# A change to a kernel

A Trainium2 kernel in raw Bass. Each change is traced through the code before it is run; then its result is given, and at the end why.

## The inputs

From the reference program:

~~~python
D_MODEL = 1024
BATCH = 1
SEQ = 256
DEPTH = 1
CHUNK = 64
N_LEFT_CHUNKS = 8
BAND = (N_LEFT_CHUNKS + 1) * CHUNK
D_MIX = D_MODEL
D_ATTN = D_MIX // 2
HEAD_DIM = 64
N_HEADS = D_ATTN // HEAD_DIM
D_POOL = D_MIX - D_ATTN
POOL_WINDOWS = (2, 4, 8, 16)
N_POOL_GROUPS = len(POOL_WINDOWS)
POOL_GROUP_DIM = D_POOL // N_POOL_GROUPS
REL_CLIP = 128
N_REL = 2 * REL_CLIP + 1
D_FF = 2816
D_IN = 3 * D_ATTN + D_POOL
EPS = 1e-6
NEG_INF = -1e30
DEPTH_2 = 2
N_MIXERS = 4
BLOCK_Q = 128
LN_EPS = 1e-5
RMS_EPS = 1e-6
DN_ALPHA = (2 * DEPTH_2) ** 0.25
DN_BETA = (8 * DEPTH_2) ** -0.25
ROPE_THETA = 500000.0
ROPE_FRACTION = 4
FOX_HEADS = 8
FOX_HEAD_DIM = D_MODEL // FOX_HEADS
DSA_HEADS = 8
DSA_HEAD_DIM = D_MODEL // DSA_HEADS
DSA_ROPE_DIM = DSA_HEAD_DIM // ROPE_FRACTION
DSA_NOPE_DIM = DSA_HEAD_DIM - DSA_ROPE_DIM
DSA_KV_RANK = 128
IDX_HEADS = 8
IDX_DIM = 64
IDX_ROPE_DIM = IDX_DIM // ROPE_FRACTION
TOPK_MAX = 256
RWKV_HEAD_DIM = 64
RWKV_HEADS = D_MODEL // RWKV_HEAD_DIM
def setup_inputs(seed=0):
    out = dict(first_inputs(seed))
    for name, value in second_inputs(seed + 1).items():
        if name != "x":
            out[name + "_2"] = value
    return out
def setup_inputs(seed=0):
    import zlib
    import numpy as np
    out = dict(_drawn_inputs(seed))
    spreads = {}
    factors = {'q_norm': 5.716, 'k_norm': 6.284, 'dsa_kv_norm_g_2': 8.0}
    for name, (base, spread) in spreads.items():
        noise = np.random.default_rng([zlib.crc32(name.encode()), seed]).standard_normal(out[name].shape)
        drawn = base * np.exp(spread * noise) if base else spread * noise
        out[name] = jnp.asarray(drawn.astype(out[name].dtype))
    for name, factor in factors.items():
        out[name] = (out[name] * factor).astype(out[name].dtype)
    return out
~~~

## The kernel

This version passes the check below. Parts that the changes do not touch are left out, as marked.

~~~python
from contextlib import ExitStack
import concourse.bass as bass
from concourse import mybir
F32 = mybir.dt.float32
F32R = mybir.dt.float32r
ALU = mybir.AluOpType
ACT = mybir.ActivationFunctionType
AX_X = mybir.AxisListType.X
P = 128
S = 256
NT = S // P
D = 1024
KD = D // P
FF = 2816
# ... lines 15 to 19 left out
LOWEST = -3e38
HALF = KD // 2
NG = FF // P
SLOT = 2048
RING = 4
ND = FF // (2 * P)
C_GU = [0, 0]
C_DN = [0, 0]
C_GU[0] = 0
C_DN[0] = C_GU[0] + NG
C_WIN = C_DN[0] + ND
C_WOUT = C_WIN + 8
C_GU[1] = C_WOUT + 4
C_DN[1] = C_GU[1] + NG
C_FG = C_DN[1] + ND
C_FQK = C_FG + 4
C_FV = C_FQK + 8
C_FO = C_FV + 4
C_DM = C_FO + 4
C_DQI = C_DM + 1
C_DG = C_DQI + 2
C_DQR = C_DG + 4
# ... lines 42 to 48 stand in the diff
H2, DH2 = 8, 128
H3, ROPE, NOPE, RANK = 8, 32, 96, 128
HI, DI, IROPE = 8, 64, 16
# ... lines 52 to 59 left out
SM_GQ, SM_GK, SM_PS, SM_BF, SM_SIGN, SM_REST, SM_EPS_RMS, SM_EPS_LN, SM_GAIN, SM_N = 0, 1, 2, 6, 7, 8, 14, 15, 16, 48
# ... lines 61 to 65 left out
def build(nc, a, out):
    ctx = ExitStack()
    with ctx:
        def sb(name, shape, dt=F32):
            return ctx.enter_context(nc.sbuf_tensor(name, shape, dt))
        def sem(name):
            return ctx.enter_context(nc.semaphore(name))
        raw = sb("raw", [P, RING, SLOT])
        whi = sb("whi", [P, RING, SLOT], F32R)
# ... lines 75 to 82 stand in the diff
        gains = sb("gains", [P, 4, D])
        par = sb("par", [P, PA_N])
        work = sb("work", [P, 7700])
        eye = sb("eye", [P, EY_N])
        cst = sb("cst", [P, CS_N])
        sm = sb("sm", [P, SM_N])
        st = sb("st", [P, 128])
        wf = sb("wf", [P, KD * 2 * H2])
        wfh = sb("wfh", [P, KD * 2 * H2], F32R)
        wfl = sb("wfl", [P, KD * 2 * H2], F32R)
        ps = ctx.enter_context(nc.psum_tensor("ps", [P, 8, BANK], F32))
# ... lines 94 to 97 left out
        eps_rms = sm[:, SM_EPS_RMS:SM_EPS_RMS + 1]
# ... lines 99 to 109 left out
        cnt = st[:, 98:100]
        zero, table, neg_mean = st[:, 120:121], st[:, 121:122], st[:, 122:123]
        def view(mem, at, n, shape=None, /, **kw):
# ... lines 113 to 120 stand in the diff
        x_sq, x_sq_sum = XN[:, 0, 0:2 * S], XN[:, 0, 2 * S:4 * S]
        idle = XN[:, 1, 0:P]
        qkn = XN[:, :, :].rearrange("p t (n c) -> p n t c", n=2)
# ... lines 124 to 136 left out
        q2t = view(work, 0, 2048, "p (h s) -> p h s", h=H2)
        k2t = view(work, 2048, 2048, "p (h s) -> p h s", h=H2)
# ... lines 139 to 142 left out
        F2 = 2 * H2
        hot = hth[0:F2, 0:2, :].rearrange("p a (h q) -> p (a h) q", q=P)
        ncum_hi, ncum_parts = htl[0:F2, 0, 0:S], htl[0:F2, 1, 0:S]
# ... lines 146 to 151 stand in the diff
        olt = view(work, 4 * SPAN, 2 * S, "p (b s) -> p b s", b=2)
        qi_sb = view(work, 2048, 1024, "p (t c) -> p t c", t=NT)
        qit = view(work, 3072, 1024, "p (k s) -> p k s", k=4)
# ... lines 155 to 184 left out
        x_sq_ready, x_sq_summed, row_rms = sem("x_sq_ready"), sem("x_sq_summed"), sem("row_rms")
# ... lines 186 to 189 left out
        hi_ready, lo_ready, chunk_used = sem("hi_ready"), sem("lo_ready"), sem("chunk_used")
# ... lines 191 to 195 left out
        gate_scaled, gu_read, silu_done, h_done = sem("gate_scaled"), sem("gu_read"), sem("silu_done"), sem("h_done")
# ... lines 197 to 204 left out
        at_psum, at_hi, at_lo = sem("at_psum"), sem("at_hi"), sem("at_lo")
        y_psum_t, y_hi, y_lo = sem("y_psum_t"), sem("y_hi"), sem("y_lo")
        f_psum, f_order, f_neg, f_exp, f_ln, f_log, cum_ready, cum_hi, cum_lo = (
            sem(n) for n in ("f_psum", "f_order", "f_neg", "f_exp", "f_ln", "f_log", "cum_ready", "cum_hi", "cum_lo"))
        hot_ready, diag_ready, row_psum, row_ready = sem("hot_ready"), sem("diag_ready"), sem("row_psum"), sem("row_ready")
        gate_ready = sem("gate_ready")
        qk2_ready, v2_act, v2_dve = sem("qk2_ready"), sem("v2_act"), sem("v2_dve")
# ... lines 212 to 216 left out
        qn_ready, lat_psum, lat_ready = sem("qn_ready"), sem("lat_psum"), sem("lat_ready")
        ktr_psum, kit_ready, krt_ready = sem("ktr_psum"), sem("kit_ready"), sem("krt_ready")
        qit_psum, qit_ready, qrt_psum, qrt_ready = sem("qit_psum"), sem("qit_ready"), sem("qrt_psum"), sem("qrt_ready")
# ... lines 220 to 226 stand in the diff
        WI_SCALE = DI ** -0.5 * HI ** -0.5
        block = ctx.enter_context(nc.Block())
        @block.sync
        def _(sp):
            def chunk(c, src):
                if c >= RING:
                    sp.wait_ge(lo_ready, c - RING + 1)
                n = src.shape[-1]
                sp.dma_start(raw[:, c % RING, 0:n], src).then_inc(raw_landed[c % RING], 16)
            def gate_up(f, blocks):
                with sp.Fori(*blocks) as j:
                    for i in range(4):
                        slot = (C_GU[f] + i) % RING
                        sp.wait_ge(lo_ready, C_GU[f] + i - RING + 1 + 4 * j)
                        sp.dma_start(raw[:, slot, :], a[f"gu{f}"][bass.ds(4 * j + i, 1)].rearrange("o p n -> p (o n)")).then_inc(raw_landed[slot], 16)
            sp.dma_start(sm[:, :], a["sm"]).then_inc(sm_landed, 16)
            for i, (k, n) in enumerate(PIECES):
                sp.dma_start(x_turned[:, k:k + n, :], a["xt"][:, k:k + n, :]).then_inc(xt_landed[i], 16)
                cols = slice(k * S, (k + n) * S)
                for c in range(2):
                    sp.dma_start(raw[:, c, cols], a["gu0"][c][:, cols]).then_inc(part_landed[2 * i + c] if k + n < KD else raw_landed[c], 16)
            for i in range(2):
                cols = slice(i * D, (i + 1) * D)
                sp.dma_start(raw[:, 2, cols], a["gu0"][2][:, cols]).then_inc(part_landed[N_PARTS] if i < 1 else raw_landed[2], 16)
            chunk(3, a["gu0"][3])
            gate_up(0, (1, 3))
            sp.dma_start(X[:, :, :], a["x"]).then_inc(x_landed, 16)
            sp.dma_start(cst[:, :], a["cst"]).then_inc(cst_landed, 16)
            sp.dma_start(par[:, :], a["par1"]).then_inc(par_landed, 16)
            sp.dma_start(wf[:, :], a["wf"]).then_inc(wf_landed, 16)
# ... lines 257 to 267 left out
            for i in range(4):
                sp.dma_start(gains[:, i, :], a["gains"][i]).then_inc(gains_landed, 16)
            gate_up(1, (1, 5))
            for i in range(20, NG):
                chunk(C_GU[1] + i, a["gu1"][i])
            for i in range(ND):
                chunk(C_DN[1] + i, a["dn1"][i])
            sp.wait_ge(resid_done, 8)
            sp.dma_start(par[:, 0:PB_LOADED], a["par2"]).then_inc(par2_landed, 16)
            for i in range(4):
                chunk(C_FG + i, a["fg"][i])
            for i in range(8):
                chunk(C_FQK + i, a["fqk"][i])
# ... lines 281 to 285 left out
            sp.wait_ge(x2_ready, 2)
            sp.dma_start(gains[:, 0, :], a["gains"][4]).then_inc(gain4_landed, 16)
# ... lines 288 to 293 left out
                chunk(C_DQN + i, a["dqn"][i])
            for i in range(4):
                chunk(C_DO + i, a["do"][i])
# ... lines 297 to 311 stand in the diff
            def turn_input(n, t, half):
                for k in range(half * HALF, (half + 1) * HALF):
                    m = pe.transpose(ps[:, k, t * P:(t + 1) * P], X[:, t, k * P:(k + 1) * P], ident)
                    if t == NT - 1:
                        m.then_inc(xt_psum, 1)
            def turn_half(n, half):
                for t in range(NT):
                    turn_input(n, t, half)
# ... lines 320 to 324 left out
            def by_tokens(c, k0, kn, cols, banks, first, last, ready=None, end=None):
                wh, wl = take(c)
                def product(k, t):
                    return three(ps[:, banks[t], 0:cols],
                                 xth[:, k0 + k, t * P:(t + 1) * P], xtl[:, k0 + k, t * P:(t + 1) * P],
                                 wh[:, k * cols:(k + 1) * cols], wl[:, k * cols:(k + 1) * cols],
                                 first and k == 0, last and k == kn - 1)
# ... lines 332 to 344 left out
                m.then_inc(chunk_used, 1)
            def squares_to_row(bank):
                pe.wait_ge(eye_landed, 16)
                pe.wait_ge(x_sq_summed, 4)
                for k in range(2):
                    m = pe.matmul(ps[:, bank, 0:S], ones, x_sq_sum[:, k * S:(k + 1) * S], start=k == 0, stop=k == 1)
                m.then_inc(row_psum, 1)
            def rstd_to_row(i, bank, diagonal):
                pe.wait_ge(diag_ready, 2 * i)
                for t in range(NT):
                    m = pe.matmul(ps[:, bank, t * P:(t + 1) * P], ones, diagonal[:, t, :], start=True, stop=True)
                m.then_inc(row_psum, 1)
# ... lines 357 to 363 left out
            def end_sums(c0, between=None):
                for t in range(NT):
                    for nb in range(2):
                        wh, wl = take(c0 + nb)
                        for k in range(HALF):
                            if between and t == 1 and nb == 1 and k == 2:
                                between()
                            m = three(ps[:, 2 * nb + t, :],
                                      xth[:, HALF + k, t * P:(t + 1) * P], xtl[:, HALF + k, t * P:(t + 1) * P],
                                      wh[:, k * BANK:(k + 1) * BANK], wl[:, k * BANK:(k + 1) * BANK], False, k == HALF - 1)
                        m.then_inc(chunk_used if t else acc_part, 1)
            def first_product(n, k):
                if k == HALF - 1:
                    rest_of_input(n)
                input_ready(n, k, 2)
# ... lines 379 to 401 stand in the diff
                                rest_of_input(n)
                        if in_halves and u == 0 and k % HALF == 0:
                            if k == 0:
                                pe.wait_ge(part_lo, N_PARTS + 1)
# ... lines 406 to 412 stand in the diff
                        for k in range(k0, k0 + kn):
                            input_ready(n, k)
                            for c in range(2):
                                if k == k0:
                                    if i < len(PIECES) - 1:
                                        pe.wait_ge(part_lo, 2 * i + c + 1)
                                    else:
# ... lines 420 to 436 stand in the diff
                for i in range(2):
                    gate_and_up(5, i)
                def down(g, t, nb):
                    c = C_DN[f] + g
                    wh, wl = whi[:, c % RING, :], wlo[:, c % RING, :]
                    for k in range(2):
                        col = (k * NT + t) * P
                        w = slice(k * D + nb * BANK, k * D + (nb + 1) * BANK)
                        m = three(ps[:, DOWN + 2 * nb + t, :],
# ... lines 446 to 451 stand in the diff
                    if g < ND - 1:
                        for t in range(NT):
                            for nb in range(2):
                                m = down(g, t, nb)
                        m.then_inc(chunk_used, 1)
# ... lines 457 to 462 left out
                down(ND - 1, 1, 1).then_inc(chunk_used, 1)
            def turn_probs(i, h, bank):
                src = [probs1, probs2, probs3][i]
                pe.wait_ge(exp_done[i], 2 * h + 2)
                for b in range(3):
                    m = pe.transpose(ps[:, bank, b * P:(b + 1) * P], src[:, h % 2, b * P:(b + 1) * P], ident)
                m.then_inc(pt_psum[i], 1)
            pe.wait_ge(zeros_ready, 1)
            for _ in range(9):
                pe.matmul(ps[:, DOWN + 3, 0:P], idle, idle, start=True, stop=True)
            ffn(0, 0)
            for nb in range(3):
                for half in range(2):
                    by_tokens(C_WIN + 2 * nb + half, half * HALF, HALF, BANK, [2 * nb, 2 * nb + 1], half == 0, half == 1,
# ... lines 477 to 485 left out
            def u_step(k):
                wh, wl = take(C_WIN + 6 + k // HALF)
# ... lines 488 to 490 left out
                if k % HALF == HALF - 1:
                    m.then_inc(chunk_used, 1)
            def scores1(h):
# ... lines 494 to 499 left out
                at = DH1 * (h % 2)
# ... lines 501 to 543 left out
            def attention_out(nb, p):
                wh, wl = take(C_WOUT + nb)
                for k in (2 * p, 2 * p + 1):
                    w = slice(k * BANK, (k + 1) * BANK)
                    for t in range(NT):
                        m = three(ps[:, 4 + 2 * nb + t, :], a1h[:, k, t * P:(t + 1) * P], a1l[:, k, t * P:(t + 1) * P], wh[:, w], wl[:, w], k == 0, False)
                if p:
                    m.then_inc(chunk_used, 1)
# ... lines 552 to 554 left out
            pe.wait_ge(at_lo, 1)
# ... lines 556 to 565 left out
            pe.wait_ge(at_lo, 2)
# ... lines 567 to 571 left out
            ffn(1, 2)
            for nb in range(2):
                for half in range(2):
# ... lines 575 to 600 stand in the diff
                    pe.wait_ge(qk2_ready, 2 * H2)
                    pe.wait_ge(hot_ready, 1)
                    pe.wait_ge(cum_lo, 1)
                if h >= 2:
                    pe.wait_ge(neg_ready[1], 2 * (h - 1))
                for t in range(NT):
                    o = ps[:, h % 2, COL[t]:COL[t] + KEYS[t]]
                    pe.matmul(o, q2t[:, h, t * P:(t + 1) * P], k2t[:, h, 0:KEYS[t]], start=True, stop=False)
# ... lines 609 to 611 left out
            for i in range(3):
                if i == 2:
                    pe.wait_ge(qk2_ready, 2 * H2)
# ... lines 615 to 620 left out
            def last_probs2(k):
                if k % 2 == 0:
                    pe.wait_ge(at_lo, 3 + k // 2)
# ... lines 624 to 658 left out
            def one_tile(c, k0, kn, cols, bank, t, first, last, middle=None):
                wh, wl = take(c)
# ... lines 661 to 675 left out
            def nope(p):
                wh, wl = take(C_DQN + p)
# ... lines 678 to 686 left out
            def index(h):
                if h >= 2:
                    pe.wait_ge(relu_ready, 2 * (h - 1))
                at = DI * (h % 2)
# ... lines 691 to 725 left out
            wh, wl = take(C_DQR)
# ... lines 727 to 764 left out
            def scores3(h):
# ... lines 766 to 771 left out
                at = ROPE * (h % 4)
# ... lines 773 to 822 left out
            pe.wait_ge(at_lo, 10)
            end_sums(C_DO + 2)
        @block.scalar
        def _(act):
            def hi(c):
# ... lines 828 to 831 left out
                if c >= RING:
                    act.wait_ge(chunk_used, c - RING + 1)
                act.activation(whi[:, c % RING, 0:n], raw[:, c % RING, 0:n], ACT.Copy).then_inc(hi_ready, 1)
            def load_table(f):
                act.activation(table, zero, f)
            def norm(r):
                act.wait_ge(resid_done, 4 * r)
                for t in range(NT):
                    act.activation(XN[:, t, :], X[:, t, :], ACT.Square, accum_out=ss[:, t:t + 1]).then_inc(sumsq_ready, 1)
                act.wait_ge(sumsq_ready, 2 * r)
                act.activation(rms, ss, ACT.Sqrt, bias=eps_rms, scale=1.0 / D).then_inc(rms_ready, 1)
            def input_hi(n, k0, kn=HALF):
                for k in range(k0, k0 + kn):
# ... lines 845 to 850 left out
                    act.activation(xth[:, k, :], src, ACT.Copy, scale=gain).then_inc(xt_hi, 1)
            def row(i, bank, dst):
                act.wait_ge(row_psum, i + 1)
                act.activation(dst, ps[:, bank, 0:S], ACT.Copy).then_inc(row_ready, 1)
# ... lines 855 to 861 stand in the diff
                    act.wait_ge(h_done, NG * f + 2 * g + 2)
# ... lines 863 to 884 stand in the diff
                        silu(j, i)
# ... lines 886 to 891 stand in the diff
                    if g + HTS < ND:
                        hidden_hi(g + HTS)
                    hi(C_DN[f] + g + RING)
# ... lines 895 to 898 left out
            def exps(i, h):
                buf = [probs1, probs2, probs3][i]
                for t in range(NT):
                    act.wait_ge(neg_ready[i], 2 * h + t + 1)
                    p = buf[:, h % 2, COL[t]:COL[t] + KEYS[t]]
                    act.activation(p, p, ACT.Exp, bias=nmax[:, h, t:t + 1], scale=-1.0, accum_out=sums[:, h, t:t + 1]).then_inc(exp_done[i], 1)
# ... lines 905 to 911 stand in the diff
            act.wait_ge(zeros_ready, 2)
            load_table(ACT.Sqrt)
# ... lines 914 to 919 left out
            part_high(2, slice(0, D), N_PARTS)
            part_high(2, slice(D, 2 * D), None)
# ... lines 922 to 926 left out
            for nb in range(3):
                hi(C_WIN + 2 * nb + RING)
                if nb < 2:
                    act.wait_ge(chunk_used, C_WIN + 2 * nb + 2)
                    for t in range(NT):
                        act.activation(sq[:, nb, t, :], ps[:, 2 * nb + t, :], ACT.Square, scale=rstd[:, t:t + 1]).then_inc(qk_sq, 1)
                if nb == 1:
                    for n in range(2):
                        act.wait_ge(qk_ss, 2 * n + 2)
                        act.activation(qkss[:, n, :, :], qkss[:, n, :, :], ACT.Sqrt, bias=eps_rms, scale=1.0 / DH1).then_inc(qk_rms, 1)
# ... lines 937 to 939 left out
            act.wait_ge(chunk_used, C_WIN + 6)
            for t in range(NT):
                act.activation(v1[:, t, :], ps[:, 4 + t, :], ACT.Copy, scale=rstd[:, t:t + 1]).then_inc(v1_ready, 1)
            for b in range(2):
                act.wait_ge(qk1_psum, 3 + b)
                act.activation(k1t[:, 2 * b:2 * b + 2, :].rearrange("p k s -> p (k s)"), ps[:, 6 + b, :], ACT.Copy,
                               scale=sm[:, SM_GK:SM_GK + 1]).then_inc(k1_ready, 1)
            hi(C_WIN + 5 + RING)
            for h in range(H1):
# ... lines 949 to 951 left out
                if h == 6:
                    act.wait_ge(chunk_used, C_WIN + 8)
                    for t in range(NT):
                        act.activation(u_sb[:, t, :], ps[:, 2 + t, :], ACT.Copy, scale=rstd[:, t:t + 1]).then_inc(u_ready, 1)
            attn_hi(0, [0], 0, a1h)
            act.wait_ge(d_psum, 2)
            act.activation(d_t[:, 2:4, :].rearrange("p g s -> p (g s)"), ps[:, 3, :], ACT.Copy).then_inc(d_act, 1)
            hi(C_WIN + 7 + RING)
            for g in range(4):
                act.wait_ge(y_psum, g // 2 + 1)
                act.activation(xth[:, 4 + g, :], ps[:, 2 + g // 2, (g % 2) * S:(g % 2) * S + S], ACT.Copy,
                               scale=sm[:, SM_PS + g:SM_PS + g + 1]).then_inc(p_hi, 1)
# ... lines 964 to 970 left out
            act.activation(wfh[:, :], wf[:, :], ACT.Copy).then_inc(wf_hi, 1)
# ... lines 972 to 975 left out
            for nb in range(2):
                hi(C_FG + 2 * nb + RING)
                hi(C_FG + 2 * nb + 1 + RING)
# ... lines 979 to 985 stand in the diff
            act.activation(fe, fe, ACT.Ln, bias=1.0).then_inc(f_ln, 1)
            load_table(ACT.Exp)
            for h in range(H2):
# ... lines 989 to 994 stand in the diff
            act.activation(v2[:, 0, 0:BANK], ps[:, 2, :], ACT.Copy, scale=rstd[:, 0:1]).then_inc(v2_act, 1)
            hi(C_FV + 2 + RING)
            exps(1, 0)
            exps(1, 1)
            act.wait_ge(chunk_used, C_FV + 4)
            act.activation(v2[:, 0, BANK:D], ps[:, 6, :], ACT.Copy, scale=rstd[:, 0:1]).then_inc(v2_act, 1)
# ... lines 1001 to 1005 left out
            def ln_std(r, t):
                act.wait_ge(var_ready, 2 * r + t + 1)
                act.activation(rms[:, t:t + 1], mv[:, t, 1:2], ACT.Sqrt, bias=eps_ln).then_inc(std_ready, 1)
            def y_parts_hi(t):
                for half in range(2):
                    act.wait_ge(y_psum_t, 2 * t + half + 1)
                    act.activation(xth[:, half * HALF:(half + 1) * HALF, t * P:(t + 1) * P],
                                   ps[:, 4 + 2 * t + half, :].rearrange("p (k s) -> p k s", k=HALF), ACT.Copy).then_inc(y_hi, 1)
            attn_hi(3, [5], 2)
            load_table(ACT.Sqrt)
# ... lines 1016 to 1028 left out
            act.activation(kvs[:, 2:4], kvs[:, 0:2], ACT.Sqrt, bias=eps_rms, scale=1.0 / RANK).then_inc(kv_rms, 1)
            hi(C_DQI + RING)
            hi(C_DQI + 1 + RING)
            for t in range(NT):
                act.activation(qi_sb[:, t, :].rearrange("p (h d) -> p h d", h=HI)[:, :, IROPE:DI],
                               ps[:, 2 + t, :].rearrange("p (h d) -> p h d", h=HI)[:, :, IROPE:DI], ACT.Copy).then_inc(qi_rest, 1)
            def nope_out(p):
                act.wait_ge(chunk_used, C_DQN + p + 1)
                act.activation(qnt[:, 2 * p:2 * p + 2, :].rearrange("p b s -> p (b s)"), ps[:, 4 + p % 2, :], ACT.Copy).then_inc(qn_ready, 1)
# ... lines 1038 to 1110 left out
        def _(pool):
# ... lines 1112 to 1132 left out
            for h in range(2):
                x = X[:, 0, h * BANK:(h + 1) * BANK]
                pool.wait_ge(last_normed, h + 1)
                pool.tensor_tensor(x, x, gains[:, 3, h * BANK:(h + 1) * BANK], ALU.mult).then_inc(last_scaled, 1)
                pool.wait_ge(last_scaled, h + 1)
                pool.tensor_tensor(x, x, gains[:, 0, h * BANK:(h + 1) * BANK], ALU.add).then_inc(y_by_pool, 1)
        @block.vector
        def _(dve):
            def lo(c):
# ... lines 1142 to 1145 left out
                dve.tensor_tensor(wlo[:, c % RING, 0:n], raw[:, c % RING, 0:n], whi[:, c % RING, 0:n].bitcast(F32), ALU.subtract).then_inc(lo_ready, 1)
# ... lines 1147 to 1149 left out
            def input_lo(n, k0, kn=HALF):
                for k in range(k0, k0 + kn):
# ... lines 1152 to 1154 left out
                    dve.scalar_tensor_tensor(out=xtl[:, k, :], in0=src, scalar=gain, in1=xth[:, k, :].bitcast(F32),
                                             op0=ALU.mult, op1=ALU.subtract).then_inc(xt_lo, 1)
            def diagonal(i, dst):
                dve.wait_ge(rstd_ready, i + 1)
                for t in range(NT):
                    dve.tensor_scalar(dst[:, t, :], ident, rstd[:, t:t + 1], None, ALU.mult).then_inc(diag_ready, 1)
            def residual(acc, t, nb, scale_acc, scale_x):
                x = X[:, t, nb * BANK:(nb + 1) * BANK]
                p = ps[:, acc + 2 * nb + t, :]
                if scale_x == 1.0:
                    i = dve.scalar_tensor_tensor(out=x, in0=p, scalar=scale_acc, in1=x, op0=ALU.mult, op1=ALU.add)
                else:
                    i = dve.scalar_tensor_tensor(out=x, in0=x, scalar=scale_x, in1=p, op0=ALU.mult, op1=ALU.add)
                i.then_inc(resid_done, 1)
            def out_residual():
                for nb in range(2):
                    dve.wait_ge(acc_part, 3 + nb + 1)
                    residual(4, 0, nb, 1.0, 1.0)
                    if nb:
                        input_lo(2, 0)
                    dve.wait_ge(chunk_used, C_WOUT + 3 + nb)
# ... lines 1176 to 1193 stand in the diff
                                      ALU.subtract).then_inc(ht_lo, 1)
                if f == 0:
                    dve.wait_ge(row_rms, 1)
                    dve.reciprocal(ffn_row, ffn_row).then_inc(row_ready, 1)
                    dve.wait_ge(row_ready, 1)
                    gate_and_up(0, 0)
                lo(C_GU[f] + RING)
                lo(C_GU[f] + 1 + RING)
                dve.wait_ge(row_ready, f + 1)
                for i in range(4):
# ... lines 1204 to 1207 left out
                    if i >= 2:
                        lo(C_GU[f] + i + RING)
                with dve.Fori(1, 5) as j:
                    for i in range(4):
                        c = C_GU[f] + RING + i
# ... lines 1213 to 1215 left out
                        dve.tensor_tensor(wlo[:, c % RING, :], raw[:, c % RING, :], whi[:, c % RING, :].bitcast(F32), ALU.subtract).then_inc(lo_ready, 1)
# ... lines 1217 to 1229 left out
                for n, (t, nb) in enumerate(((0, 0), (1, 0), (0, 1), (1, 1))):
                    if n < 3:
                        dve.wait_ge(acc_part, parts + n + 1)
                    else:
                        dve.wait_ge(chunk_used, C_DN[f] + ND)
                    residual(DOWN, t, nb, 0.5, 1.0)
                    if n == 2:
                        input_lo(2 * f + 1, 0)
            def masked(i, h, add, bank=0):
# ... lines 1239 to 1242 left out
                for t in range(NT):
                    dve.tensor_tensor_reduce(out=buf[:, h % 2, COL[t]:COL[t] + KEYS[t]], in0=ps[:, bank + h % 2, COL[t]:COL[t] + KEYS[t]], in1=add(t),
                                             scale=-1.0, scalar=-LOWEST, op0=ALU.add, op1=ALU.min, accum_out=nmax[:, h, t:t + 1]).then_inc(neg_ready[i], 1)
            def probs_out(i, h, bank):
                buf = [pt1, pt2, pt3][i]
                dve.wait_ge(pt_psum[i], h + 1)
                if h >= 2:
                    dve.wait_ge(pv_psum[i], h - 1)
                dve.tensor_copy(buf[:, h % 2, :], ps[:, bank, 0:SPAN]).then_inc(pt_ready[i], 1)
# ... lines 1252 to 1259 stand in the diff
                else:
                    dve.wait_ge(part_hi, part + 1)
                dve.tensor_tensor(wlo[:, c, cols], raw[:, c, cols], whi[:, c, cols].bitcast(F32), ALU.subtract).then_inc(lo_ready if part is None else part_lo, 1)
# ... lines 1263 to 1270 left out
            part_rest(2, slice(0, D), N_PARTS)
            part_rest(2, slice(D, 2 * D), None)
# ... lines 1273 to 1286 left out
            for n in range(2):
# ... lines 1288 to 1290 left out
                dve.tensor_tensor(qkss[:, n, :, :], qkss[:, n, :, :], rstd.unsqueeze(2).broadcast_to([P, NT, H1]), ALU.mult).then_inc(qk_inv, 1)
                dve.wait_ge(qk_inv, 2 * n + 2)
                for t in range(NT):
                    dve.tensor_tensor(qkn[:, n, t, :].rearrange("p (h d) -> p h d", h=H1), ps[:, 2 * n + t, :].rearrange("p (h d) -> p h d", h=H1),
                                      qkss[:, n, t, :].unsqueeze(2).broadcast_to([P, H1, DH1]), ALU.mult).then_inc(qkn_ready, 1)
            lo(C_WIN + 3 + RING)
            lo(C_WIN + 4 + RING)
            for b in range(2):
                dve.wait_ge(qk1_psum, b + 1)
                dve.tensor_scalar(q1t[:, 2 * b:2 * b + 2, :].rearrange("p k s -> p (k s)"), ps[:, b, :], sm[:, SM_GQ:SM_GQ + 1], SCALE1, ALU.mult, ALU.mult).then_inc(q1_ready, 1)
            dve.wait_ge(par_landed, 16)
            def four_heads(p):
# ... lines 1303 to 1307 left out
                for t in range(NT):
                    dve.tensor_tensor(attn1[:, t, p * S:(p + 1) * S].rearrange("p (h d) -> p h d", h=4), ps[:, p, t * S:(t + 1) * S].rearrange("p (h d) -> p h d", h=4),
                                      rinv[:, heads, t].unsqueeze(2).broadcast_to([P, 4, DH1]), ALU.mult).then_inc(a_done[0], 1)
# ... lines 1311 to 1321 left out
            for g in range(4):
                dve.wait_ge(p_hi, 2 * (g // 2) + 2)
                dve.scalar_tensor_tensor(out=xtl[:, 4 + g, :], in0=ps[:, 2 + g // 2, (g % 2) * S:(g % 2) * S + S], scalar=sm[:, SM_PS + g:SM_PS + g + 1],
                                         in1=xth[:, 4 + g, :].bitcast(F32), op0=ALU.mult, op1=ALU.subtract).then_inc(p_lo, 1)
# ... lines 1326 to 1334 left out
            diagonal(1, ffn_diag)
            dve.wait_ge(wf_hi, 1)
            dve.wait_ge(wf_landed, 16)
            dve.tensor_tensor(wfl[:, :], wf[:, :], wfh[:, :].bitcast(F32), ALU.subtract).then_inc(wf_lo, 1)
# ... lines 1339 to 1343 left out
            diagonal(2, diag)
            dve.tensor_tensor(hot, ident[0:F2, 0:H2].unsqueeze(2).broadcast_to([F2, H2, P]), ident[0:F2, H2:F2].unsqueeze(2).broadcast_to([F2, H2, P]), ALU.add).then_inc(hot_ready, 1)
# ... lines 1346 to 1348 left out
            dve.wait_ge(xt_psum, 3 * KD)
            for t in range(NT):
                dve.scalar_tensor_tensor(out=X[:, t, :], in0=X[:, t, :], scalar=rstd[:, t:t + 1], in1=gains[:, 0, :],
# ... lines 1352 to 1358 stand in the diff
            dve.scalar_tensor_tensor(out=fa, in0=fz, scalar=-1.0, in1=fz, op0=ALU.mult, op1=ALU.min).then_inc(f_neg, 1)
            dve.tensor_scalar(fm, fz, 0.0, None, ALU.min).then_inc(f_order, 1)
            lo(C_FG + 2 + RING)
            lo(C_FG + 3 + RING)
            dve.wait_ge(f_order, 3)
            dve.wait_ge(f_ln, 1)
            dve.tensor_tensor(fl, fe, fm, ALU.subtract).then_inc(f_log, 1)
            dve.wait_ge(f_log, 1)
            dve.tensor_tensor_scan(ncum, fl, fl, zero[0:F2, :], ALU.add, ALU.bypass).then_inc(cum_ready, 1)
            for h in range(H2):
                if h == 5:
                    dve.wait_ge(cum_hi, 1)
                    dve.tensor_scalar(fz, ncum_hi.bitcast(F32), sm[0:F2, SM_SIGN:SM_SIGN + 1], None, ALU.mult).then_inc(f_order, 1)
                    dve.wait_ge(f_order, 4)
                    dve.scalar_tensor_tensor(out=ncum_parts, in0=ncum, scalar=sm[0:F2, SM_REST:SM_REST + 1], in1=fz, op0=ALU.mult, op1=ALU.add).then_inc(cum_lo, 1)
# ... lines 1374 to 1381 stand in the diff
            def causal(h):
                masked(1, h, lambda t: mask[:, P:2 * P] if t == 0 else mask)
            values_out(0)
# ... lines 1385 to 1388 left out
            def gated(i, h, gate, done):
# ... lines 1390 to 1393 left out
                for t in range(NT):
                    g = gate[:, t, h * P:(h + 1) * P]
                    dve.scalar_tensor_tensor(out=g, in0=ps[:, 4 + h // 2, (h % 2) * S + t * P:(h % 2) * S + (t + 1) * P], scalar=rinv[:, h, t:t + 1],
                                             in1=g, op0=ALU.mult, op1=ALU.mult).then_inc(a_done[i], 1)
# ... lines 1398 to 1411 left out
            def y_parts_lo(t, half):
                dve.wait_ge(y_hi, 2 * t + half + 1)
                at = (slice(None), slice(half * HALF, (half + 1) * HALF), slice(t * P, (t + 1) * P))
                dve.tensor_tensor(xtl[at], ps[:, 4 + 2 * t + half, :].rearrange("p (k s) -> p k s", k=HALF), xth[at].bitcast(F32), ALU.subtract).then_inc(y_lo, 1)
# ... lines 1416 to 1473 left out
            def rotate(dst, src, heads, cos, sin):
# ... lines 1475 to 1477 left out
                half = n // 2
# ... lines 1479 to 1599 left out
def arrays_of(i):
# ... lines 1601 to 1634 left out
    bias = i["rel_bias"][0][:, np.clip(dist, -128, 128) + 128].transpose(1, 0, 2).copy()
# ... lines 1636 to 1670 left out
~~~

## The check

Each version is built for the chip and then run in the instruction-level simulator with its race detector on. The run must end, and the outputs must be finite and agree with the reference within bounds. A version can fail by a data race, a semaphore race, a deadlock, NaN or inf, wrong values, a read of memory that it has not written, or a refusal by the build. The simulator fills memory that was never written with NaN and refuses most reads of bytes that still belong to an earlier tile.

## Change 1, to the kernel above

~~~diff
--- before.py
+++ after.py
@@ -42,7 +42,7 @@
 C_DQN = C_DQR + 1
 C_DO = C_DQN + 3
 N_CHUNKS = C_DO + 4
-GU, DOWN = 0, 4
+DOWN, ROW = 4, 7
 PIECES = [(0, 1), (1, 1), (2, 2), (4, 2), (6, 2)]
 N_PARTS = 2 * (len(PIECES) - 1)
 H1, DH1 = 8, 64
@@ -75,8 +75,8 @@
         wlo = sb("wlo", [P, RING, SLOT], F32R)
         X = sb("X", [P, NT, D])
         XN = sb("XN", [P, NT, D])
-        xth = sb("xth", [P, KD, S], F32R)
-        xtl = sb("xtl", [P, KD, S], F32R)
+        xt = sb("xt", [P, KD, 2, S], F32R)
+        xth, xtl = xt[:, :, 0, :], xt[:, :, 1, :]
         HTS = 3
         hth = sb("hth", [P, HTS, BANK], F32R)
         htl = sb("htl", [P, HTS, BANK], F32R)
@@ -113,8 +113,7 @@
             v = mem[:, at:at + n]
             return v.rearrange(shape, **kw) if shape else v
         h_sb = view(work, 0, NG * S, "p (g s) -> p g s", g=NG)
-        sg_sb = view(work, NG * S, 2 * S, "p (b s) -> p b s", b=2)
-        up_sb = view(work, NG * S + 2 * S, 2 * S, "p (b s) -> p b s", b=2)
+        gu_sb = view(work, NG * S, 4 * S, "p (b u s) -> p b u s", b=2, u=2)
         ffn_row = view(work, NG * S + 4 * S, S)
         ffn_diag = view(work, NG * S + 5 * S, S, "p (t k) -> p t k", t=NT)
         x_turned = view(work, 7700 - KD * S, KD * S, "p (k s) -> p k s", k=KD)
@@ -146,6 +145,7 @@
         fz, fm, fa, fe, fl, ncum = (par[0:F2, PB_FOX + S * i:PB_FOX + S * (i + 1)] for i in range(6))
         diag = view(work, 6144, 256, "p (t k) -> p t k", t=NT)
         rstd_row = view(work, 6400, 256)
+        qk_sum = view(work, 6656, 4 * S, "p (b n s) -> p b n s", b=2, n=2)
         qnt = view(work, 0, NQ * S, "p (b s) -> p b s", b=NQ)
         probs3 = view(work, 0, 2 * SPAN, "p (b k) -> p b k", b=2)
         pt3 = view(work, 2 * SPAN, 2 * SPAN, "p (b k) -> p b k", b=2)
@@ -220,7 +220,8 @@
         idx_psum, relu_ready, isc_done, topk_order = sem("idx_psum"), sem("relu_ready"), sem("isc_done"), sem("topk_order")
         olt_ready, o3_psum = sem("olt_ready"), sem("o3_psum")
         last_stats, last_centred, last_normed, last_scaled = (sem(n) for n in ("last_stats", "last_centred", "last_normed", "last_scaled"))
-        y_by_pool, y_by_dve, y_stored = sem("y_by_pool"), sem("y_by_dve"), [sem(f"y_stored{i}") for i in range(4)]
+        y_by_pool, y_by_dve, y_stored = sem("y_by_pool"), sem("y_by_dve"), sem("y_stored")
+        gu_cross, qk2_cross, qk2_sum = sem("gu_cross"), sem("qk2_cross"), sem("qk2_sum")
         SCALE1 = DH1 ** -0.5
         SCALE2 = DH2 ** -0.5
         SCALE3 = (ROPE + NOPE) ** -0.5
@@ -297,15 +298,22 @@
             for n in range(2 * NT):
                 t, half = n // 2, slice(n % 2 * BANK, (n % 2 + 1) * BANK)
                 sp.wait_ge(y_by_dve if t else y_by_pool, n % 2 + 1)
-                sp.dma_start(out[t * P:(t + 1) * P, half], X[:, t, half]).then_inc(y_stored[n], 16)
-            for n in range(2 * NT):
-                sp.wait_ge(y_stored[n], 16)
+                sp.dma_start(out[t * P:(t + 1) * P, half], X[:, t, half]).then_inc(y_stored, 16)
+            sp.wait_ge(y_stored, 16 * 2 * NT)
         @block.tensor
         def _(pe):
             def three(o, xh, xl, wh, wl, start, stop):
                 pe.matmul(o, xh, wh, start=start, stop=False)
                 pe.matmul(o, xh, wl, start=False, stop=False)
                 return pe.matmul(o, xl, wh, start=False, stop=stop)
+            def both_halves(bank, wh, wl, k, first, last):
+                x = xt[:, k, :, :].rearrange("p a s -> p (a s)")
+                small = ps[:, bank, S:2 * S], wl, xth[:, k, :]
+                if last:
+                    pe.matmul(*small, start=False, stop=False)
+                    return pe.matmul(ps[:, bank, :], wh, x, start=False, stop=True)
+                pe.matmul(ps[:, bank, :], wh, x, start=first, stop=False)
+                return pe.matmul(*small, start=False, stop=False)
             def take(c):
                 pe.wait_ge(lo_ready, c + 1)
                 return whi[:, c % RING, :], wlo[:, c % RING, :]
@@ -379,23 +387,24 @@
             def ffn(f, n):
                 def gate_and_up(j, i):
                     static = isinstance(j, int)
-                    c, b = C_GU[f] + i, GU + i
+                    c = C_GU[f] + i
                     if not (static and j == 0):
                         pe.wait_ge(gu_read, NG * f + i - 3 + 4 * j)
-                    elif f == 1 and i == 3:
-                        pe.wait_ge(gu_read, NG + 1)
+                    elif i == 3:
+                        pe.wait_ge(row_ready, f + 1)
                     in_halves = f == 0 and static and j == 0 and i == 2
+                    opening = f == 1 and static and j == 0 and i == 0
                     if not in_halves:
                         pe.wait_ge(lo_ready, c + 1 + 4 * j)
                     wh, wl = whi[:, c % RING, :], wlo[:, c % RING, :]
-                    if f == 1 and static and j == 0 and i == 0:
-                        steps, banks = [(k, u) for half in range(2) for u in range(2) for k in range(half * HALF, (half + 1) * HALF)], [b, GU + 3]
+                    if opening:
+                        steps = [(k, u) for half in range(2) for u in range(2) for k in range(half * HALF, (half + 1) * HALF)]
                     elif in_halves:
-                        steps, banks = [(k, u) for k in range(KD) for u in range(2)], [b, DOWN + 1 + i]
+                        steps = [(k, u) for k in range(KD) for u in range(2)]
                     else:
-                        steps, banks = [(k, u) for u in range(2) for k in range(KD)], [b, b]
+                        steps = [(k, u) for u in range(2) for k in range(KD)]
                     for k, u in steps:
-                        if f == 1 and static and j == 0 and i == 0:
+                        if opening:
                             if u == 0:
                                 input_ready(n, k, HALF)
                             elif k == 0:
@@ -406,7 +415,7 @@
                             else:
                                 pe.wait_ge(lo_ready, 3)
                         w = slice(k * S + u * P, k * S + (u + 1) * P)
-                        m = three(ps[:, banks[u], u * S:(u + 1) * S], wh[:, w], wl[:, w], xth[:, k, :], xtl[:, k, :], k == 0, k == KD - 1)
+                        m = both_halves(2 * i + u, wh[:, w], wl[:, w], k, k == 0, k == KD - 1)
                     m.then_inc(chunk_used, 1)
                 def first_pair():
                     for i, (k0, kn) in enumerate(PIECES):
@@ -420,17 +429,16 @@
                                         pe.wait_ge(lo_ready, c + 1)
                                 for u in range(2):
                                     w = slice(k * S + u * P, k * S + (u + 1) * P)
-                                    m = three(ps[:, (DOWN + 1 if u else GU) + c, u * S:(u + 1) * S], whi[:, c, w], wlo[:, c, w],
-                                              xth[:, k, :], xtl[:, k, :], k == 0, k == KD - 1)
+                                    m = both_halves(2 * c + u, whi[:, c, w], wlo[:, c, w], k, k == 0, k == KD - 1)
                                 if k == KD - 1:
                                     m.then_inc(chunk_used, 1)
                 if f == 0:
                     first_pair()
-                    squares_to_row(DOWN)
+                    squares_to_row(ROW)
                 for i in range(2 * (1 - f), 4):
                     gate_and_up(0, i)
                     if f == 1 and i == 1:
-                        rstd_to_row(1, DOWN, ffn_diag)
+                        rstd_to_row(1, ROW, ffn_diag)
                 with pe.Fori(1, 5) as j:
                     for i in range(4):
                         gate_and_up(j, i)
@@ -446,6 +454,7 @@
                                   hth[:, g % HTS, col:col + P], htl[:, g % HTS, col:col + P],
                                   wh[:, w], wl[:, w], g == 0 and k == 0, g == ND - 1 and k == 1)
                     return m
+                pe.wait_ge(gu_read, NG * f + 20)
                 for g in range(ND):
                     pe.wait_ge(ht_lo, ND * f + g + 1)
                     take(C_DN[f] + g)
@@ -575,26 +584,25 @@
                     by_tokens(C_FG + 2 * nb + half, half * HALF, HALF, BANK, [2 * nb, 2 * nb + 1], half == 0, half == 1,
                               ready=(lambda k: first_product(3, k)) if nb == 0 else None)
                     if nb and not half:
-                        rstd_to_row(2, 5, diag)
+                        rstd_to_row(2, 7, diag)
                 if nb == 0:
                     pe.wait_ge(wf_lo, 1)
                     for k in range(KD):
                         w = slice(k * F2, (k + 1) * F2)
-                        m = three(ps[0:F2, 4, 0:S], wfh[:, w], wfl[:, w], xth[:, k, :], xtl[:, k, :], k == 0, k == KD - 1)
+                        m = three(ps[0:F2, 6, 0:S], wfh[:, w], wfl[:, w], xth[:, k, :], xtl[:, k, :], k == 0, k == KD - 1)
                     m.then_inc(f_psum, 1)
             for h in range(H2):
                 c = C_FQK + h
                 wh, wl = take(c)
-                if h == 0:
+                if h == 1:
                     pe.wait_ge(f_order, 1)
-                if h == 1:
                     pe.wait_ge(row_ready, 3)
-                if h >= 4:
-                    pe.wait_ge(qk2_ready, 2 * (h - 3))
+                if h >= 2:
+                    pe.wait_ge(qk2_sum, h - 1)
                 for n in range(2):
                     for k in range(KD):
                         w = slice(k * S + n * P, k * S + (n + 1) * P)
-                        m = three(ps[:, 4 + h % 4, n * S:(n + 1) * S], wh[:, w], wl[:, w], xth[:, k, :], xtl[:, k, :], k == 0, k == KD - 1)
+                        m = both_halves(4 + 2 * (h % 2) + n, wh[:, w], wl[:, w], k, k == 0, k == KD - 1)
                 m.then_inc(chunk_used, 1)
             def scores2(h):
                 if h == 0:
@@ -855,7 +863,12 @@
             def ffn(f):
                 def silu(j, i):
                     act.wait_ge(gate_scaled, NG * f + i + 1 + 4 * j)
-                    act.activation(sg_sb[:, i % 2, :], sg_sb[:, i % 2, :], ACT.Silu).then_inc(silu_done, 1)
+                    act.activation(gu_sb[:, i % 2, 0, :], gu_sb[:, i % 2, 0, :], ACT.Silu).then_inc(silu_done, 1)
+                def cross(j, i):
+                    act.wait_ge(chunk_used, C_GU[f] + i + 1 + 4 * j)
+                    if not (isinstance(j, int) and f + j == 0 and i < 2):
+                        act.wait_ge(h_done, NG * f + i - 1 + 4 * j)
+                    act.activation(gu_sb[:, i % 2, :, :], ps[:, 2 * i:2 * i + 2, S:2 * S], ACT.Copy).then_inc(gu_cross, 1)
                 def hidden_hi(g):
                     if g >= HTS:
                         act.wait_ge(chunk_used, C_DN[f] + g - HTS + 1)
@@ -863,22 +876,28 @@
                     act.activation(hth[:, g % HTS, :], h_sb[:, 2 * g:2 * g + 2, :].rearrange("p g s -> p (g s)"), ACT.Copy).then_inc(ht_hi, 1)
                 if f == 0:
                     act.wait_ge(row_psum, 1)
-                    act.activation(ffn_row, ps[:, DOWN, 0:S], ACT.Sqrt, bias=eps_rms, scale=1.0 / D).then_inc(row_rms, 1)
+                    act.activation(ffn_row, ps[:, ROW, 0:S], ACT.Sqrt, bias=eps_rms, scale=1.0 / D).then_inc(row_rms, 1)
+                    cross(0, 0)
+                    cross(0, 1)
                     hi(C_GU[f] + RING)
                     load_table(ACT.Silu)
                     hi(C_GU[f] + 1 + RING)
                 else:
+                    cross(0, 0)
                     hi(C_GU[f] + RING)
+                    cross(0, 1)
                     hi(C_GU[f] + 1 + RING)
-                    row(f, DOWN, ffn_row)
+                    row(f, ROW, ffn_row)
                 silu(0, 0)
                 silu(0, 1)
                 for i in range(2, 4):
+                    cross(0, i)
                     hi(C_GU[f] + i + RING)
                     silu(0, i)
                 with act.Fori(1, 5) as j:
                     for i in range(4):
                         c = C_GU[f] + RING + i
+                        cross(j, i)
                         act.wait_ge(raw_landed[c % RING], 16 * (c // RING + 1) + 16 * j)
                         act.wait_ge(chunk_used, c - RING + 1 + 4 * j)
                         act.activation(whi[:, c % RING, :], raw[:, c % RING, :], ACT.Copy).then_inc(hi_ready, 1)
@@ -886,6 +905,7 @@
                 for g in range(HTS):
                     hidden_hi(g)
                 for i in range(2):
+                    cross(5, i)
                     hi(C_GU[f] + 20 + i + RING)
                     silu(5, i)
                 for g in range(ND - 1):
@@ -905,7 +925,7 @@
             def attn_hi(n, banks, k0, h=xth):
                 for j, b in enumerate(banks):
                     act.wait_ge(at_psum, n + j + 1)
-                    act.activation(h[:, k0 + 2 * j:k0 + 2 * j + 2, :].rearrange("p k s -> p (k s)"), ps[:, b, :], ACT.Copy).then_inc(at_hi, 1)
+                    act.activation(h[:, k0 + 2 * j:k0 + 2 * j + 2, :], ps[:, b, :].rearrange("p (k s) -> p k s", k=2), ACT.Copy).then_inc(at_hi, 1)
             def part_high(c, cols, part):
                 act.wait_ge(raw_landed[c] if part is None else part_landed[part], 16)
                 act.activation(whi[:, c, cols], raw[:, c, cols], ACT.Copy).then_inc(hi_ready if part is None else part_hi, 1)
@@ -979,7 +999,7 @@
                 for t in range(NT):
                     act.activation(gate2[:, t, nb * BANK:(nb + 1) * BANK], ps[:, 2 * nb + t, :], ACT.Silu, scale=rstd[:, t:t + 1]).then_inc(gate_ready, 1)
                 if nb == 0:
-                    row(2, 5, rstd_row)
+                    row(2, 7, rstd_row)
             act.wait_ge(f_neg, 1)
             act.activation(fe, fa, ACT.Exp).then_inc(f_exp, 1)
             act.wait_ge(f_exp, 1)
@@ -989,6 +1009,11 @@
                 if h == 4:
                     act.wait_ge(cum_ready, 1)
                     act.activation(ncum_hi, ncum, ACT.Copy).then_inc(cum_hi, 1)
+                act.wait_ge(chunk_used, C_FQK + h + 1)
+                if h >= 2:
+                    act.wait_ge(qk2_ready, 2 * (h - 1))
+                bank = 4 + 2 * (h % 2)
+                act.activation(qk_sum[:, h % 2, :, :], ps[:, bank:bank + 2, S:2 * S], ACT.Copy).then_inc(qk2_cross, 1)
                 hi(C_FQK + h + RING)
             hi(C_FV + RING)
             hi(C_FV + 1 + RING)
@@ -1176,18 +1201,15 @@
                     residual(4, 1, nb, 1.0, 1.0)
             def ffn(f, parts):
                 def gate_and_up(j, i):
-                    dve.wait_ge(chunk_used, C_GU[f] + i + 1 + 4 * j)
-                    if not (isinstance(j, int) and f + j == 0 and i < 2):
-                        dve.wait_ge(h_done, NG * f + i - 1 + 4 * j)
-                    dve.tensor_tensor(sg_sb[:, i % 2, :], ps[:, GU + i, 0:S], ffn_row, ALU.mult).then_inc(gate_scaled, 1)
-                    up_bank = GU + i
-                    if isinstance(j, int) and j == 0:
-                        up_bank = [DOWN + 1, DOWN + 2, DOWN + 3, 3][i] if f == 0 else [3, 1, 2, 3][i]
-                    dve.tensor_tensor(up_sb[:, i % 2, :], ps[:, up_bank, S:2 * S], ffn_row, ALU.mult).then_inc(gu_read, 1)
+                    dve.wait_ge(gu_cross, NG * f + i + 1 + 4 * j)
+                    g = gu_sb[:, i % 2, :, :]
+                    dve.tensor_tensor(g, ps[:, 2 * i:2 * i + 2, 0:S], g, ALU.add).then_inc(gu_read, 1)
+                    dve.wait_ge(gu_read, NG * f + i + 1 + 4 * j)
+                    dve.tensor_tensor(g, g, ffn_row.unsqueeze(1).broadcast_to([P, 2, S]), ALU.mult).then_inc(gate_scaled, 1)
                 def hidden(at, n, b):
                     dve.wait_ge(silu_done, NG * f + n)
-                    dve.wait_ge(gu_read, NG * f + n)
-                    dve.tensor_tensor(h_sb[:, at, :], sg_sb[:, b, :], up_sb[:, b, :], ALU.mult).then_inc(h_done, 1)
+                    dve.wait_ge(gate_scaled, NG * f + n)
+                    dve.tensor_tensor(h_sb[:, at, :], gu_sb[:, b, 0, :], gu_sb[:, b, 1, :], ALU.mult).then_inc(h_done, 1)
                 def hidden_lo(g):
                     dve.wait_ge(ht_hi, ND * f + g + 1)
                     dve.tensor_tensor(htl[:, g % HTS, :], h_sb[:, 2 * g:2 * g + 2, :].rearrange("p g s -> p (g s)"), hth[:, g % HTS, :].bitcast(F32),
@@ -1252,8 +1274,8 @@
             def attn_lo(n, banks, k0, hi=xth, rest=xtl):
                 for j, b in enumerate(banks):
                     dve.wait_ge(at_hi, n + j + 1)
-                    h = hi[:, k0 + 2 * j:k0 + 2 * j + 2, :].rearrange("p k s -> p (k s)")
-                    dve.tensor_tensor(rest[:, k0 + 2 * j:k0 + 2 * j + 2, :].rearrange("p k s -> p (k s)"), ps[:, b, :], h.bitcast(F32), ALU.subtract).then_inc(at_lo, 1)
+                    h = hi[:, k0 + 2 * j:k0 + 2 * j + 2, :]
+                    dve.tensor_tensor(rest[:, k0 + 2 * j:k0 + 2 * j + 2, :], ps[:, b, :].rearrange("p (k s) -> p k s", k=2), h.bitcast(F32), ALU.subtract).then_inc(at_lo, 1)
             def part_rest(c, cols, part):
                 if part is None:
                     dve.wait_ge(hi_ready, c + 1)
@@ -1352,7 +1374,7 @@
                                          op0=ALU.mult, op1=ALU.mult).then_inc(x2_ready, 1)
             dve.wait_ge(row_ready, 3)
             dve.wait_ge(f_psum, 1)
-            dve.tensor_tensor(fz, ps[0:F2, 4, 0:S], rstd_row[0:F2, :], ALU.mult).then_inc(f_order, 1)
+            dve.tensor_tensor(fz, ps[0:F2, 6, 0:S], rstd_row[0:F2, :], ALU.mult).then_inc(f_order, 1)
             dve.wait_ge(f_order, 1)
             dve.tensor_scalar(fz, fz, sm[0:F2, SM_BF:SM_BF + 1], None, ALU.add).then_inc(f_order, 1)
             dve.wait_ge(f_order, 2)
@@ -1374,8 +1396,12 @@
                 if C_FQK + h + RING < C_FO:
                     lo(C_FQK + h + RING)
                 dve.wait_ge(chunk_used, C_FQK + h + 1)
-                dve.scalar_tensor_tensor(out=q2t[:, h, :], in0=ps[:, 4 + h % 4, 0:S], scalar=SCALE2, in1=rstd_row, op0=ALU.mult, op1=ALU.mult).then_inc(qk2_ready, 1)
-                dve.tensor_tensor(k2t[:, h, :], ps[:, 4 + h % 4, S:2 * S], rstd_row, ALU.mult).then_inc(qk2_ready, 1)
+                bank = 4 + 2 * (h % 2)
+                dve.wait_ge(qk2_cross, h + 1)
+                dve.tensor_tensor(qk_sum[:, h % 2, :, :], ps[:, bank:bank + 2, 0:S], qk_sum[:, h % 2, :, :], ALU.add).then_inc(qk2_sum, 1)
+                dve.wait_ge(qk2_sum, h + 1)
+                dve.scalar_tensor_tensor(out=q2t[:, h, :], in0=qk_sum[:, h % 2, 0, :], scalar=SCALE2, in1=rstd_row, op0=ALU.mult, op1=ALU.mult).then_inc(qk2_ready, 1)
+                dve.tensor_tensor(k2t[:, h, :], qk_sum[:, h % 2, 1, :], rstd_row, ALU.mult).then_inc(qk2_ready, 1)
             def values_out(nb):
                 dve.wait_ge(chunk_used, C_FV + 2 * nb + 2)
                 dve.tensor_scalar(v2[:, 1, nb * BANK:(nb + 1) * BANK], ps[:, 3 + 4 * nb, :], rstd[:, 1:2], None, ALU.mult).then_inc(v2_dve, 1)
~~~

### Trace

1. Hunks in order.
- Constants: GU goes, DOWN=4 stays, ROW=7 is new.
- SBUF: xth and xtl become halves of one tile, xt [P, 8, 2, 256].
- work: sg_sb and up_sb become gu_sb (5632..6656). New qk_sum is at 6656..7680.
- Semaphores: y_stored becomes one. gu_cross, qk2_cross and qk2_sum are added.
- SP: four stores increment one semaphore, then one wait for 64.
- PE: `both_halves` is added. Gate/up chunks use banks 2i and 2i+1, the row goes to bank 7, and a wait precedes `down`.
- PE, second mixer: row in bank 7, forget product in bank 6, q/k in banks 4+2(h%2)+n.
- ACT: `cross` in the FFN and a cross copy per FQK head. attn_hi uses 3-D operands.
- DVE: add then scale in gate_and_up, a changed wait in hidden, 3-D attn_lo, bank 6 for fz, and a sum before q2t/k2t.

2. Arithmetic of `both_halves`. `ps[:, bank, :]` takes wh against 512 columns, xh then xl, which are adjacent in xt. Columns 0:S hold wh·xh. Columns S:2S hold wh·xl, and `small` adds wl·xh there. Only k=0 starts, with the wide product, so its clear of the whole bank precedes every other write of the group. At k=7 the small product precedes the wide one with stop. The sum of the halves equals the three old products. The moving operand is 512 columns and the output is 2 KiB, exactly one bank; the Trainium skill's PSUM page sets that limit for a matmul. Does another group start in the same bank meanwhile? Each (i,u) owns its bank, interleaved k steps included, so no.

3. First FFN banks. first_pair fills 0..3, `squares_to_row(ROW)` fills bank 7, i=2 fills 4 and 5, i=3 fills 6 and 7. Can i=3 overwrite the row before ACT reads it? `elif i == 3: pe.wait_ge(row_ready, f + 1)` waits for 1, which the reciprocal posts after row_rms, posted by the ACT read. For f=1 the value 2 comes from `row(f, ROW, ffn_row)` itself. Closed. The idle matmuls also use bank 7, earlier on the same PE.

4. Reuse of banks. Chunk m=4 (j=1, i=0) waits for gu_read NG*f+1, the add of chunk 0. That add first waits for gu_cross 1, so both ACT and DVE have left banks 0 and 1. Middle, m=14: 11, the add of chunk 10. Last, m=21 (j=5, i=1): 18, chunk 17. `down` writes 4..7, which chunks 18 and 19 used last; `pe.wait_ge(gu_read, NG * f + 20)` covers them. Chunks 20 and 21 sit in 0..3. The next transposes into 0..3 follow the last `ht_lo` wait, hence the hidden products of 20 and 21.

5. Second FFN opening. The input transposes use all eight banks. Bank 0 is written after `input_ready(n, k, HALF)`, bank 1 once k=0..3 have passed that. Its body is left out, but the xtl the PE consumes for k=0 and k=1 comes from banks 0 and 1, and xtl itself subtracts xth, so both reads precede it. Chunk 1 and the row in bank 7 follow the full input. Are the banks otherwise safe? Banks 4 and 5 for i=2 are past the k=7 input too. Closed.

6. gu_sb slots. `cross` for m waits for h_done NG*f+m-1, so hidden product m-2 has left slot m%2. For f=1, m=0 the value is 21, covering chunk 20 of the first FFN, the last user of slot 0; m=1 waits for 22. The add waits for gu_cross, the scale for gu_read m+1, Silu for gate_scaled, hidden for silu_done and gate_scaled. Same-engine reads after writes are thus guarded, as the VectorE page of the Trainium skill requires.

7. Does the first cross destroy x_turned (5652..7700)? It waits for chunk_used 1, which follows all eight xth/xtl pieces, and row_psum 1, which follows the squares. All its readers are finished.

8. Deadlock in the FFN. ACT now does cross(m), hi(m+4), silu(m). cross(2) needs hidden(0), which needs silu(0), issued earlier. In general cross(m) needs hidden(m-2) and silu(m-2) is earlier. Could DVE sit on lo(m+4) before hidden(m-2)? The DVE lines placing `hidden` are partly left out. The earlier gate_and_up(m) itself waited for h_done m-1 on DVE, so hidden(m-2) precedes gate(m) there; the tail order around lo(25) is not shown. No printed line makes a cycle. In f=1, cross(0) and cross(1) need only 21 and 22, already met.

9. Second mixer. The forget product in bank 6 and the row in bank 7 come after all inputs of n=3 have been read. h=0 writes banks 4 and 5, so it needs neither read. h=1 writes 6 and 7 after f_order 1 (the DVE read) and row_ready 3 (the ACT read). h=2 waits for qk2_sum 1, h=7 for 6, the sum of head 5 in the same banks. Each sum waits for its qk2_cross, so both readers are done. Later work passes `qk2_ready, 2 * H2` before scores and before the third value step.

10. qk_sum slots. ACT at h waits for qk2_ready 2(h-1): at h=2 that is 2, both outputs of head 0; at h=7 it is 12, through head 5. DVE at h may first wait in lo(h+4), which needs hi after cross(h), which needs only head h-2; DVE has completed that. At h=5 DVE waits for cum_hi, posted by ACT before cross(4). No cycle. Its bytes overlap ffn_row and ffn_diag, both finished in the second FFN. Some mixer views are left out; the printed ones, among them diag (6144..6400) and rstd_row (6400..6656), stay clear.

11. Operands. `ps[:, 2 * i:2 * i + 2, S:2 * S]` spans two banks with partition in dim 0; the Trainium skill's errata page allows one instruction to read several banks. Each DVE add has one PSUM input, within the one allowed. ffn_row broadcasts by a zero step. xth is no longer contiguous over k: both printed merges `p k s -> p (k s)` of it, in attn_hi and attn_lo, were rewritten as splits of the PSUM side. y_parts_hi and y_parts_lo are already 3-D. SBUF total does not grow.

12. Stores. Partial counts of y_stored could mix four DMAs, but the only wait is for 64, the full total, so no intermediate value is relied on.

13. Weighing. No fault follows from the printed lines. The riskiest new access is the ACT copy into gu_sb across the FFN boundary, closed against the first FFN's own reads of gu_sb by `act.wait_ge(h_done, NG * f + i - 1 + 4 * j)`. What remains is the unseen DVE order and unseen views of work. The forecast is a pass.

Verdict before the run: it passes the check (chance of passing: 84 in 100).

### Result

The version passed the check. It also gave the right result on a Trainium2 chip.

## Why change 1 passed

A near version failed with a data race:

~~~text
RaceCondition: Single-core race (core 0)
WRITE(work) without proper synchronization with prior op READ(work) which is Pool instruction #7, but this WRITE is only synchronized with Pool instructions through #4.
Prior Instruction I-4643 :  PL TensorTensor wait:S[xt_landed1]>=16 out=[dt.float32@XN_set+512:[[2048, 128], [1, 512]]] in=[dt.float32@work_set+5652:[[7700, 128], [1, 512]], dt.float32@work_set+5652:[[7700, 128], [1, 512]]] op=AluOpType.mult  update:S[x_sq_summed]++1
[cut]
~~~

From that version to this one:

~~~diff
--- before.py
+++ after.py
@@ -875,13 +875,14 @@
                     act.wait_ge(h_done, NG * f + 2 * g + 2)
                     act.activation(hth[:, g % HTS, :], h_sb[:, 2 * g:2 * g + 2, :].rearrange("p g s -> p (g s)"), ACT.Copy).then_inc(ht_hi, 1)
-                cross(0, 0)
                 if f == 0:
-                    cross(0, 1)
                     act.wait_ge(row_psum, 1)
                     act.activation(ffn_row, ps[:, ROW, 0:S], ACT.Sqrt, bias=eps_rms, scale=1.0 / D).then_inc(row_rms, 1)
+                    cross(0, 0)
+                    cross(0, 1)
                     hi(C_GU[f] + RING)
                     load_table(ACT.Silu)
                     hi(C_GU[f] + 1 + RING)
                 else:
+                    cross(0, 0)
                     hi(C_GU[f] + RING)
                     cross(0, 1)
~~~

The place where this could most easily break is the first `cross` of the first FFN. It writes `gu_sb`, columns 5632 to 6656 of `work`, while `x_turned` occupies 5652 to 7700, so the two share bytes. `x_turned` is read by the engines that form xth and xtl, and by Pool, which squares it.

In this version ACT first does `act.wait_ge(row_psum, 1)`. That increment comes from `squares_to_row`, which does `pe.wait_ge(x_sq_summed, 4)` before its matmuls, so the wait orders ACT behind the squaring.

In the near version `cross(0, 0)` stood before `if f == 0:` and `cross(0, 1)` before the `row_psum` wait. Their guard was only `act.wait_ge(chunk_used, C_GU[f] + i + 1 + 4 * j)`, which follows the gate and up products. Those need xth and xtl but not the squares. The message shows this: a write to `work` was ordered only through Pool instruction #4, while Pool instruction #7, I-4643, read `work_set+5652` over 512 columns and incremented `x_sq_summed`. The writer is cut from the message; by the diff it is likely `cross(0, 0)`. The deciding rule, that a buffer which another engine has read may be rewritten only after a wait that follows its last reader, comes from the message and the code.

The trace in hindsight. The forecast was right. Step 7 decided it: it set `x_turned`, 5652..7700, against the new buffer and named `row_psum 1`, "which follows the squares", the line that the near version lacked in time.

Step 13 called the FFN boundary the riskiest access; the near version's fault was the opening of the first FFN, which step 7 had already closed.

Step 8 rested on the unseen places of `hidden` and the order around the last chunks, step 10 on the left-out views of `work`, and step 5 on the unseen body of `input_ready`. The passing run settles these for the simulator, and the correct chip result shows no hang there.

To carry over. When a new scratch buffer overlaps an older view, check that the first write waits on a signal that follows every reader on every engine; a signal from matmuls that have not waited for it does not cover a side reader such as Pool's squares.
